# A change to a kernel

A Trainium2 kernel in raw Bass. Each change is traced through the code before it is run; then its result is given, and at the end why.

## The inputs

From the reference program:

~~~python
D_MODEL = 1024
BATCH = 1
SEQ = 512
DEPTH = 1
HEAD_DIM = 64
N_ATTN_HEADS = 8
ATTN_WIDTH = N_ATTN_HEADS * HEAD_DIM
N_SGU_GROUPS = 8
SGU_GROUP_DIM = 64
SGU_WIDTH = N_SGU_GROUPS * SGU_GROUP_DIM
MIX_WIDTH = ATTN_WIDTH + SGU_WIDTH
IN_WIDTH = 3 * ATTN_WIDTH + 2 * SGU_WIDTH
DILATION_PATTERNS = ((128, 1), (512, 4), (2048, 16))
SGU_CHUNK = 128
ROPE_THETA = 500000.0
ROT_DIM = HEAD_DIM // 4
N_GROUPS = 4
EXPERTS_PER_GROUP = 8
TOP_K = 2
EXPERT_FF = 256
LN_EPS = 1e-5
NEG_INF = -1e30
DEEPNORM_ALPHA = (2 * DEPTH) ** 0.25
DEEPNORM_BETA = (8 * DEPTH) ** -0.25
DEPTH_2 = 2
GRID_W = 64
CTX_LEN = 256
N_EVEN = (DEPTH_2 + 1) // 2
N_ODD = DEPTH_2 // 2
EPS = 1e-6
ROPE_BASE = 10000.0
CHUNK = 128
Q_BLOCK = 128
RET_HEADS = 8
RET_DK = 64
RET_DV = 64
RET_WIDTH = RET_HEADS * RET_DV
SSD_HEADS = 8
SSD_HEADDIM = 64
SSD_INNER = SSD_HEADS * SSD_HEADDIM
SSD_GROUPS = 2
SSD_STATE = 128
SSD_CONV = 5
CONV_CH = SSD_INNER + 2 * SSD_GROUPS * SSD_STATE
MLA_HEADS = 16
def setup_inputs(seed=0):
    out = dict(first_inputs(seed))
    for name, value in second_inputs(seed + 1).items():
        if name != "x":
            out[name + "_2"] = value
    return out
def setup_inputs(seed=0):
    import zlib
    import numpy as np
    out = dict(_drawn_inputs(seed))
    spreads = {}
    factors = {'sgu_ln_b': 7.937,
     'b_group': 8.0,
     'b_expert': 8.0,
     'ssd_conv_b_2': 6.224,
     'ssd_d_2': 8.0,
     'ssd_norm_w_2': 8.0,
     'ret_gn_w_2': 8.0,
     'mla_q_norm_w_2': 8.0,
     'mla_kv_norm_w_2': 8.0,
     'final_norm_w_2': 2.79}
    for name, (base, spread) in spreads.items():
        noise = np.random.default_rng([zlib.crc32(name.encode()), seed]).standard_normal(out[name].shape)
        drawn = base * np.exp(spread * noise) if base else spread * noise
        out[name] = jnp.asarray(drawn.astype(out[name].dtype))
    for name, factor in factors.items():
        out[name] = (out[name] * factor).astype(out[name].dtype)
    return out
~~~

## The kernel

This version passes the check below. Parts that the changes do not touch are left out, as marked.

~~~python
import numpy as np
import concourse.bass as bass
from concourse import mybir
P = 128
F32 = mybir.dt.float32
# ... lines 6 to 12 stand in the diff
S_, D = 512, 1024
FF = 2816
# ... lines 15 to 21 stand in the diff
    le = (i[:, None] <= i[None, :]).astype(np.float32)
    def axial(rot):
        n = rot // 4
        inv = np.float32(10000.0) ** (-np.arange(n, dtype=np.float32) / np.float32(n))
        row = np.repeat(np.arange(S_ // 64), 64).astype(np.float32)
# ... lines 27 to 32 left out
    inv = np.float32(500000.0) ** (-np.arange(0, 16, 2, dtype=np.float32) / np.float32(16))
    v = dict(ident=np.eye(P), ones=np.ones((P, P)), U=le, L=le.T, SL=(i[:, None] > i[None, :]),
             dm=i[None, :] - i[:, None],
# ... lines 36 to 41 stand in the diff
    d = t[:, None] - t[None, :]
    c = ((d >= 0) & (d <= 128)).astype(int) + ((d >= 0) & (d % 4 == 0)) + ((d >= 0) & (d % 16 == 0))
    lnc = 8.0 * np.array([-1e30, 0.0, np.log(2.0), np.log(3.0)], np.float32)[c]
    lnc = lnc.reshape(4, P, S_).transpose(1, 0, 2).reshape(P, 4 * S_)
# ... lines 46 to 60 stand in the diff
    xb_copy=("h1_T_copy", 8), cq_copy=("z_copy", 12), cqb_copy=("cq_copy", 4), ck_copy=("g_silu", 12), kp_copy=("conv_silu", 8),
    k_high=("conv_raw", 16), scaled=("cond", 1), o2_copy=("scaled", 4),
# ... lines 63 to 71 stand in the diff
    token_ids=("selected", 1), conv_w=("wsp_m", 1), log_a=("conv_w", 1), cums_used=("log_a", 1), neg_cum=("cums_used", 1))
class Lane:
    def __init__(self, e, own):
        self.e, self.own, self.passed, self.raised, self.tally, self.last = e, own, {}, {}, {}, None
    def wait_ge(self, sig, value):
        if value > 0 and sig.base + value > self.passed.get(sig.sem.name, 0):
            self.e.wait_ge(sig.sem, sig.base + value)
            self.passed[sig.sem.name] = sig.base + value
    def settle(self):
        if self.last:
            self.wait_ge(*self.last)
    def up(self, ins, sig):
        sig = sig or self.own
        assert sig.before is None or self.raised[sig.before[0]] == sig.before[1]
        n = self.raised[sig.name] = self.raised.get(sig.name, 0) + 1
        self.last = (sig, n)
        return ins.then_inc(sig.sem, 1)
    def tt(self, dst, a, b, op, inc=None):
        return self.up(self.e.tensor_tensor(dst, a, b, op), inc)
    def ts(self, dst, a, s1, s2, op0, op1=None, inc=None):
        if op1 is None:
            return self.up(self.e.tensor_scalar(dst, a, s1, None, op0), inc)
        return self.up(self.e.tensor_scalar(dst, a, s1, s2, op0, op1), inc)
    def stt(self, dst, a, s, b, op0, op1, inc=None):
        return self.up(self.e.scalar_tensor_tensor(dst, a, s, b, op0, op1), inc)
    def red(self, dst, a, op, neg=False, inc=None):
        return self.up(self.e.tensor_reduce(dst, a, AX, op, negate=neg), inc)
    def recip(self, dst, a, inc=None):
        return self.up(self.e.reciprocal(dst, a), inc)
    def copy(self, dst, src, inc=None):
        return self.up(self.e.tensor_copy(dst, src), inc)
    def fn(self, dst, src, f, inc=None, **kw):
        return self.up(self.e.activation(dst, src, f, **kw), inc)
    def cast(self, dst, src, inc=None):
        return self.up(self.e.copy(dst, src), inc)
    def mul(self, dst, src, by, inc=None):
        return self.up(self.e.mul(dst, src, by), inc)
    def acc(self, out, pairs, inc=None):
        for k, (l, r) in enumerate(pairs):
            ins = self.e.matmul(out, l, r, start=k == 0, stop=k == len(pairs) - 1)
        if inc:
            self.up(ins, inc)
    def each(self, outs, inc=None):
        for o, l, r in outs:
            ins = self.e.matmul(o, l, r, start=True, stop=True)
        if inc:
            self.up(ins, inc)
    def turns(self, pairs, ident, inc):
        for o, i_ in pairs:
            ins = self.e.transpose(o, i_, ident[0:i_.shape[0], 0:i_.shape[0]])
        self.up(ins, inc)
class Chain:
    def __init__(self, lane):
        self.lane = lane
    def tt(self, *a, **k):
        self.lane.settle()
        return self.lane.tt(*a, **k)
    def ts(self, *a, **k):
        self.lane.settle()
        return self.lane.ts(*a, **k)
    def stt(self, *a, **k):
        self.lane.settle()
        return self.lane.stt(*a, **k)
    def red(self, *a, **k):
        self.lane.settle()
        return self.lane.red(*a, **k)
# ... lines 138 to 140 left out
    def copy(self, *a, **k):
        self.lane.settle()
        return self.lane.copy(*a, **k)
# ... lines 144 to 146 left out
class Signal:
    def __init__(self, name, sem, base, before=None):
        self.name, self.sem, self.base, self.before = name, sem, base, before
class Sems:
    def __init__(self, nc, follows):
        self.nc, self.follows, self.had = nc, follows, {}
    def __call__(self, name):
        if name not in self.had:
            if name in self.follows:
                before, total = self.follows[name]
                sig = self(before)
                self.had[name] = Signal(name, sig.sem, sig.base + total, (before, total))
# ... lines 159 to 161 left out
def bc(ap, n):
    return ap.unsqueeze(2).to_broadcast([P, ap.shape[1], n])
# ... lines 164 to 170 left out
def program(nc, A, out):
    S = Sems(nc, FOLLOWS)
    base = (nc.sbuf_base + 31) // 32 * 32
    def at(name, col, cols, dt=F32):
        return nc.alloc_sbuf_tensor_at(name, [P, cols], dt, offset=base + 4 * col)
    PS = nc.alloc_psum_tensor("PS", [P, 4096], F32)
# ... lines 177 to 183 stand in the diff
    E0 = 18328
    AT, ATr = at("AT", E0, 6144), at("ATr", E0, 6144, F32R)
    MIX, MIXr = at("MIX", E0 + 6144, 6144), at("MIXr", E0 + 6144, 6144, F32R)
    R, X = at("R", E0 + 12288, 12288), at("X", E0 + 24576, 6144)
    Rr = at("Rr", E0 + 12288, 12288, F32R)
# ... lines 189 to 198 left out
    C, o = {}, 0
    for n, w in CONST:
        C[n] = con[:, o:o + w]
        o += w
    ident, ones, iot = C["ident"], C["ones"], C["iot"]
# ... lines 204 to 214 left out
    U = []
    def piece(src, freed, hi=None, pool=False):
        U.append(dict(src=src, k=src.shape[0] // P, n=src.shape[1], freed=freed, hi=hi, hi_free=None, ord=None, pool=pool))
# ... lines 218 to 240 left out
    W0 = A["ret_ssd_w_in_2"][0]
    WQK = len(U)
# ... lines 243 to 288 left out
    for hf in range(2):
# ... lines 290 to 313 left out
    def fetch(s, n, *after):
        u = U[n]
        if n >= 4:
            s.wait_ge(*U[n - 4]["freed"])
        for x in after:
            s.wait_ge(*x)
        s.e.dma_start(cut(u, u["raw"]), u["src"].rearrange("(k p) n -> p k n", p=P)).then_inc(S(f"piece{u['slot']}").sem, 16)
# ... lines 321 to 350 left out
        a.fn(dst, src, f, inc=S("val"), **kw)
# ... lines 352 to 364 left out
    def ln_dve(v, x, n, g, b, eps, scratch, inc):
        stat, mv, rs = scratch[:, 0:12], scratch[:, 12:14], scratch[:, 14:15]
# ... lines 367 to 377 left out
        c.tt(x, x, b, ALU.add, inc=inc)
# ... lines 379 to 396 left out
    def ada_pe(p, c):
        if c < 24:
            w, b, q = ada_weights(p, c), ada_bank(c // 12), c % 12
            p.wait_ge(S("bcol"), 1)
            for i in range(2):
                for j in range(4):
                    k = 2 * j + i
                    ins = p.e.matmul(PS[32 * j:32 * j + 32, 512 * b:512 * b + 512], cTv[:, k, 22 - 2 * q:54 - 2 * q], w[k // 4][:, k % 4, :],
# ... lines 405 to 425 left out
    cond = X[0:16, 0:128]
# ... lines 427 to 432 left out
    rows = X[:, 3072:4096]
# ... lines 434 to 436 left out
    def begin_sp(s):
        def tile(j):
            s.e.dma_start(hl[:, j, :], A["x"][0][128 * j:128 * j + 128, :]).then_inc(S(f"x_in{j}").sem, 16)
        s.e.dma_start(con[:, 0:128], A["con"][:, 0:128]).then_inc(S("ident").sem, 16)
        tile(0)
        fetch(s, 0)
# ... lines 443 to 449 stand in the diff
        for q in range(8):
            j, b = q // 2, q % 2
            p.wait_ge(S(f"x_in{j}"), 16)
            if q == 2:
                p.wait_ge(S("cond"), 1)
# ... lines 455 to 464 left out
        a.fn(cond, cond, ACT.Silu, inc=S("cond"))
# ... lines 466 to 490 left out
    def spatial_sp(s):
# ... lines 492 to 494 left out
        s.e.dma_start(rows[:, 0:512], row(A["sgu_ln_g"][0], 512)).then_inc(S("in1").sem, 16)
        s.e.dma_start(rows[:, 512:1024], row(A["sgu_ln_b"][0], 512)).then_inc(S("in1").sem, 16)
    def angles_dve(v):
# ... lines 498 to 501 left out
        magic, pi = 12582912.0, 3.1415925
# ... lines 503 to 533 left out
    def keep_busy(p, b, n):
        for _ in range(n):
            p.e.matmul(bk(b, 128), ident, ident, start=True, stop=True)
# ... lines 537 to 544 left out
    def proj1_pe(p):
        p.wait_ge(S("x_low"), 8)
        def turn(i):
            p.wait_ge(S("roped1"), i + 1)
            p.wait_ge(S("qkT_copy"), i - 1)
            x = tmp[i % 2]
            p.turns([(bk(6 + i % 2, 128, 128 * b), x[:, 128 * b:128 * b + 128]) for b in range(4)], ident, S("qk_T"))
        def spatial(t):
            p.wait_ge(S("vs_norm"), t + 1)
# ... lines 554 to 771 left out
    def out1_pe(p):
# ... lines 773 to 790 left out
        for c in range(2):
            w = [landed(p, W_O + 2 * c), landed(p, W_O + 2 * c + 1)]
            for t in range(4):
# ... lines 794 to 798 left out
                p.wait_ge(S("added1"), g - 2)
# ... lines 800 to 810 left out
    def out1_act(a):
        for k in range(4):
            a.wait_ge(S("mix_T"), k + 1)
# ... lines 814 to 825 left out
    def out1_dve(v):
# ... lines 827 to 831 left out
        for c in range(2):
            for t in range(4):
                g = 4 * c + t
                hv = hl[:, t, 512 * c:512 * c + 512]
                v.wait_ge(S("out1"), g + 1)
# ... lines 837 to 855 left out
    def out1_pool(g):
        gates_kept(g)
        for t in range(4):
            g.wait_ge(S("h1"), t + 1)
# ... lines 860 to 880 stand in the diff
        p.e.matmul(bk(0, 160), C["U"], AS5, start=True, stop=False)
        for q in range(4):
# ... lines 883 to 891 stand in the diff
        answer(a, dd, dd, ACT.Exp)
    def route_dve(v):
# ... lines 894 to 920 left out
        c.red(m2, v8(e2), ALU.max)
        first_of(o2, e2, m2)
        v.wait_ge(S("logit_m"), 4)
        v.up(v.e.memset(AS5[:, 128:160], 0.0), None)
# ... lines 925 to 976 stand in the diff
        c.recip(ps[:, 0:4], ps[:, 0:4])
        c.tt(dd, m2, m1, ALU.subtract, inc=S("arg"))
# ... lines 979 to 983 left out
    XSLOT = [(HIw[:, 0:2048], (S("proj1"), 40)), (HIw[:, 2048:4096], (S("proj1"), 40)), (gate[:, :], (S("ada_row"), 16)),
# ... lines 985 to 987 left out
    hg = [MIX[:, 4096:5120], MIX[:, 5120:6144], X[:, 0:1024]]
    yo = [MIX[:, 2048:3072], MIX[:, 3072:4096]]
    sil, ab, abT = ([MIX[:, a_ + 256 * j:a_ + 256 * j + 256] for j in range(2)] for a_ in (0, 512, 1024))
    aT = AT[:, :].rearrange("p (k t) -> p k t", k=8)
# ... lines 992 to 1056 stand in the diff
            g.up(g.e.memset(x, 0.0), None)
        g.wait_ge(S("token_ids"), 1)
        g.settle()
# ... lines 1060 to 1066 stand in the diff
            if j == 0:
                g.wait_ge(S("ada_add"), 2)
# ... lines 1069 to 1076 stand in the diff
                                       bounds_check=2 * S_ - 1, oob_is_err=False).then_inc(S(f"y_kept{q % 2}").sem, 16)
    def experts_pe(p):
        def rows(j):
            p.wait_ge(S(f"rows{j % 3}"), 16 * (j // 3 + 1))
            for b in range(2):
                p.wait_ge(S("rowsA"), j)
# ... lines 1083 to 1111 stand in the diff
            p.wait_ge(S("hid_T_copy"), j)
            p.turns([(bk(4, 128, 128 * f), ab[j % 2][:, 128 * f:128 * f + 128]) for f in range(2)], ident, S("hid_T"))
        def tail_half(q):
            p.wait_ge(S("normed"), q // 2 + 1)
# ... lines 1116 to 1152 stand in the diff
                a.wait_ge(S("h1_kept"), 64)
# ... lines 1154 to 1219 stand in the diff
        return x[:, 128 * k:128 * k + 128] if len(x.shape) == 2 else x[:, k, :]
# ... lines 1221 to 1272 left out
    w_v = [HIw[:, 2048 * b:2048 * b + 2048].rearrange("p (k n) -> p k n", k=4) for b in range(2)]
# ... lines 1274 to 1280 left out
    def qkv_pe(p):
        def project(i):
# ... lines 1283 to 1286 left out
            if w == "v":
                p.wait_ge(S("w_v"), 32)
# ... lines 1289 to 1294 left out
        def turn(i):
            m, x = T6.index(i), src6(i)
            p.wait_ge(*((S("roped6"), R6.index(i) + 1) if i in R6 else (S("proj6_copy"), i + 1)))
            p.wait_ge(S("qk6_copy"), m - 1)
# ... lines 1299 to 1339 left out
    def qkv_act(a):
        def copy(i):
            w, t = G6[i]
            a.wait_ge(S("proj6"), i + 1)
            if i == 0:
                a.wait_ge(S("down"), 2 * NTILE)
                a.wait_ge(S("normed_T"), 4)
            if w == "q":
                m = [j for j in T6 if G6[j][0] == "q" and G6[j][1] % 2 == t % 2 and j < i]
                if m:
                    a.wait_ge(S("qk6_T"), T6.index(m[-1]) + 1)
                a.cast(qtmp[t % 2], bk(i % 4), inc=S("proj6_copy"))
            elif w == "k":
                a.mul(rk[:, t, :], bk(i % 4), 0.125, inc=S("proj6_copy"))
            else:
                if t < 4:
                    a.wait_ge(S("combined"), 4)
                a.cast(rv[:, t, :], bk(i % 4), inc=S("proj6_copy"))
        def turned(i):
            m = T6.index(i)
            dst = (rqT, rkT)[G6[i][0] == "k"]
            t = G6[i][1]
            a.wait_ge(S("qk6_T"), m + 1)
            a.cast(dst[:, :, 128 * t:128 * t + 128], bk(4 + m % 2).rearrange("p (k t) -> p k t", k=4), inc=S("qk6_copy"))
# ... lines 1364 to 1468 left out
    def qkv_sp(s):
        for n in range(2, 4):
            fetch(s, WQK + n, (S("down"), 2 * NTILE))
# ... lines 1472 to 1479 stand in the diff
                g.e.dma_start(cmb[2 * (t % 2) + s_], yd[S_ * s_ + 128 * t:S_ * s_ + 128 * t + 128, :]).then_inc(S(f"gathered{t}").sem, 16)
        g.up(g.e.memset(MIX[:, 3712:3968], 0.0), None)
        g.wait_ge(S("h2"), 4)
        for dst, src in ((dl, row(A["ret_decay_logit_2"][0].rearrange("a h -> (a h)"), 16)),
# ... lines 1484 to 1488 left out
            g.e.dma_start(dst, src).then_inc(S("params").sem, 16)
# ... lines 1490 to 1499 left out
        for i, t in enumerate(YS):
            g.wait_ge(S("qk6_copy"), 8)
# ... lines 1502 to 1506 left out
            elif i >= 4:
                g.wait_ge(S("y_r"), (2, 3)[i - 4])
# ... lines 1509 to 1522 left out
        c.tt(u, x, u, ALU.min, inc=S("arg"))
        ask(v)
        c.ts(w, u, 1.0, None, ALU.add, inc=S("arg"))
# ... lines 1526 to 1538 left out
    def decay_dve(v):
# ... lines 1540 to 1548 left out
        for j in range(2):
            rs = slice(64 * j, 64 * j + 64)
# ... lines 1551 to 1570 left out
        a.fn(CUT, CUT, ACT.Exp, inc=S("val"))
# ... lines 1572 to 1580 left out
    RAW_AT, Y_AT = (3, 4), (2, 6)
    after_state = lambda e, n: [s[0:2] for s in STATES].index((e, n)) + 1
    Y_STATE = [{5: 0, 0: 1, 1: 2, 2: 3, 3: 4}, {4: 0, 3: 1, 2: 2, 1: 3, 0: 4}]
# ... lines 1584 to 1803 left out
        a.fn(ea, alog, ACT.Exp, inc=S("exp_a"))
        softplus_act(a, X[:, 5632:5728], X[:, 5728:5824], sm[:, 32:128])
        def turned(b):
            for j, (t0, nt) in enumerate(((0, 4), (4, 2))):
                to = xt[:, t0:t0 + nt, 128 * b:128 * b + 128] if b < 4 else bt[:, t0:t0 + nt, 128 * (b - 4):128 * (b - 4) + 128]
                a.wait_ge(S("xb_T"), 2 * b + j + 1)
                a.cast(to, bk(4 + j, 128 * nt).rearrange("p (t d) -> p t d", t=nt), inc=S("xb_copy"))
# ... lines 1811 to 2097 left out
        v.tt(y, y, SZ[ON[m]], ALU.mult, inc=S("z_gated"))
# ... lines 2099 to 2245 left out
                def down(n, n_dn, part, start, stop):
                    t, c = n // 2, n % 2
                    cs, cc = slice(128 * t, 128 * t + 128), slice(512 * c, 512 * c + 512)
                    terms = three([(acv[gs[i] % 2][0][:, f, cs], acv[gs[i] % 2][1][:, f, cs]) for i in part for f in range(2)],
                                  [(ws[i][0][:, f, cc], ws[i][1][:, f, cc]) for i in part for f in range(2)])
                    for i, (a_, b_) in enumerate(terms):
                        ins = p.e.matmul(bk(4 + n_dn % 3), a_, b_, start=start and i == 0, stop=stop and i == len(terms) - 1)
                    if stop:
                        p.up(ins, S(f"down{l}"))
# ... lines 2255 to 2697 left out
        hf, x = g // 4, 2 * (g % 4)
# ... lines 2699 to 2708 left out
        hf, x = g // 4, 2 * (g % 4)
# ... lines 2710 to 2720 left out
        hf, t = m // 6, m % 6
# ... lines 2722 to 2838 left out
        def turned(n):
            t = units[n - 2][1]
            a.wait_ge(S("p2_T"), 2 * (n - 2) + 1)
            a.wait_ge(S("o2"), units[n - 2][0])
            a.cast(pTm[:, 0:4, 128 * t:128 * t + 128], bk(4).rearrange("p (b q) -> p b q", b=4), inc=S("pT_act"))
# ... lines 2844 to 2977 left out
    nothing = lambda x, t: None
    def last_act(a, t):
        a.wait_ge(S("down_add1"), DOWN_AT[1][8] + 2 * t + 2)
# ... lines 2981 to 2986 left out
    def last_pool(g):
        g.wait_ge(S("outp1"), 8)
# ... lines 2989 to 3062 left out
    def sync(e):
# ... lines 3064 to 3066 left out
        for n in range(2, WQK):
# ... lines 3068 to 3073 left out
            if n == 6:
# ... lines 3075 to 3083 stand in the diff
            if n == RWO + 1:
                fetch(s, n, (S("z_gated"), 3))
            elif n in (RET + 2, RET + 3):
                fetch(s, n, (S("y_r"), 6))
# ... lines 3088 to 3116 left out
~~~

## The check

Each version is built for the chip and then run in the instruction-level simulator with its race detector on. The run must end, and the outputs must be finite and agree with the reference within bounds. A version can fail by a data race, a semaphore race, a deadlock, NaN or inf, wrong values, a read of memory that it has not written, or a refusal by the build. The simulator fills memory that was never written with NaN and refuses most reads of bytes that still belong to an earlier tile.

## Change 1, to the kernel above

~~~diff
--- before.py
+++ after.py
@@ -6,7 +6,7 @@
 F32R = mybir.dt.float32r
 I32 = mybir.dt.int32
 U32 = mybir.dt.uint32
-NTILE = 24
+NTILE = 16
 ALU = mybir.AluOpType
 ACT = mybir.ActivationFunctionType
 AX = mybir.AxisListType.X
@@ -15,7 +15,7 @@
 ALPHA = 2.0 ** 0.25
 EPS1, EPS2 = 1e-5, 1e-6
 CONST = [("ident", 128), ("ones", 128), ("U", 128), ("L", 128), ("SL", 128), ("dm", 128),
-         ("jp1", 1), ("rj", 1), ("invf", 8), ("rank4", 4), ("rank8", 8), ("iot", 128), ("tid", 4),
+         ("jp1", 1), ("rj", 1), ("invf", 8), ("rank4", 4), ("rank8", 8), ("iot", 128), ("tid", 4), ("hh", 32),
          ("cosR", 128), ("sinR", 128), ("cosM", 64), ("sinM", 64)]
 def constants():
     i = np.arange(P)
@@ -36,6 +36,7 @@
              jp1=(i + 1)[:, None], rj=(P - i)[:, None], invf=np.tile(inv, (P, 1)),
              rank4=np.tile(4 - np.arange(4), (P, 1)), rank8=np.tile(8 - np.arange(8), (P, 1)),
              iot=np.tile(i, (P, 1)), tid=i[:, None] + P * np.arange(4)[None, :],
+             hh=np.tile(8 * (np.arange(32) // 4) + np.arange(32) % 4, (P, 1)),
              cosR=cR, sinR=sR, cosM=cM, sinM=sM)
     pack = np.concatenate([np.asarray(v[n], np.float32) for n, _ in CONST], 1)
     t = np.arange(S_)
@@ -46,15 +47,15 @@
     return np.ascontiguousarray(pack), np.ascontiguousarray(lnc)
 FOLLOWS = dict(
     score2=("score", 32), o2=("o", 4), p2_T=("prob_T", 32), qk6_T=("qk_T", 8), k_nope=("qk6_T", 12), kv_s=("kv_r", 6),
-    y_s=("y_r", 6), sc_s=("raw_r", 6), outp0=("out1", 8), outp1=("outp0", 12), gu0=("up", 24),
-    gu1=("gu0", 88), down0=("down", 48), down1=("down0", 72), mixed_T=("mix_T", 4), conv_in=("gproj", 12), zproj=("conv_in", 16),
+    y_s=("y_r", 6), sc_s=("raw_r", 6), outp0=("out1", 8), outp1=("outp0", 12), gu0=("up", 32),
+    gu1=("gu0", 88), down0=("down", 32), down1=("down0", 72), mixed_T=("mix_T", 4), conv_in=("gproj", 12), zproj=("conv_in", 16),
     q_pe=("cq_b", 4), q_nope=("ckv", 6), v_m=("zproj", 12), q_pe_T=("mixed_T", 16), k_pe_T=("cq_T", 8), xb_T=("h1_T", 8), cq_T=("xb_T", 12), linv=("wsp_T", 3), ck_T=("linv", 4),
     cum_s=("spatial", 4), o_high=("kp_copy", 1), o_low=("skip", 6), gate_T=("ada_T", 2), crow=("gate_copy", 1), shifted=("crow", 2), cum_all0=("gathered0", 32), cum_all1=("gathered1", 32), in3=("in1", 80),
     cum_kept=("gate_kept", 128), gate_copy=("ada_copy", 2), row_ids=("ranks", 1), cums=("row_ids", 1),
     conv_w_T=("cond_T", 1), norm_w_T=("conv_w_T", 1), cq_a=("dt_raw", 2), kpe=("logit_m", 4), rows_T=("x_T", 8), proj6=("proj1", 40),
     exp2=("exp1", 32), pT_act=("prob_T_copy", 32),
     a_high=("x_high", 8), a_high0=("a_high", 8), a_high1=("a_high0", 6),
-    gu_silu0=("silu", 24), gu_silu1=("gu_silu0", 44), ac_high0=("rowsA", 24), ac_high1=("ac_high0", 11), qk6_copy=("qkT_copy", 8),
+    gu_silu0=("silu", 16), gu_silu1=("gu_silu0", 44), ac_high0=("rowsA", 16), ac_high1=("ac_high0", 11), qk6_copy=("qkT_copy", 8),
     q_high=("qk6_copy", 12), proj6_copy=("act1", 16), q_pe_copy=("proj6_copy", 18),
     q_pe_high=("cqb_copy", 4), k_pe_high=("ck_copy", 6), v_take=("kp_raw", 2), cq_high=("xb_copy", 12), ck_high=("z_silu", 6),
     pe_high=("mixed_T_copy", 16), weighted_a=("expanded", 10), wq_high=("sq_z", 6), kv_high=("decay_exp", 6), mixed_T_copy=("mix_T_copy", 4),
@@ -63,9 +64,9 @@
     a_low=("x_low", 8), a_low0=("a_low", 8), a_low1=("a_low0", 6), inverse1=("v_copy", 4), q_low=("inverse1", 4), linv_copy=("roped1", 8), roped6=("linv_copy", 4), q_rope=("roped6", 8),
     mixer_s=("mixer_r", 6), state_s=("state_r", 10),
     gated_r=("gated", 4), y_sum_s=("gated_r", 6), z_gated=("y_sum_s", 6), v_mid=("combined", 4), gated_out0=("z_gated", 6),
-    gated_out1=("gated_out0", 12), res_add0=("added1", 8), res_add1=("res_add0", 12), gu_mul0=("hidden", 24), gu_mul1=("gu_mul0", 44),
-    ac_low0=("rowsD", 24), ac_low1=("ac_low0", 11), down_mul0=("y_copy0", 24), down_mul1=("down_mul0", 72),
-    down_add1=("down_add0", 72), ssd_norm=("vs_norm", 4), cq_norm=("ssd_norm", 6), ck_norm=("cq_norm", 4), prob2=("ck_norm", 6), k_low=("hid_T_copy", 24),
+    gated_out1=("gated_out0", 12), res_add0=("added1", 8), res_add1=("res_add0", 12), gu_mul0=("hidden", 16), gu_mul1=("gu_mul0", 44),
+    ac_low0=("rowsD", 16), ac_low1=("ac_low0", 11), down_mul0=("y_copy0", 16), down_mul1=("down_mul0", 72),
+    down_add1=("down_add0", 72), ssd_norm=("vs_norm", 4), cq_norm=("ssd_norm", 6), ck_norm=("cq_norm", 4), prob2=("ck_norm", 6), k_low=("hid_T_copy", 16),
     k_pe_low=("mixer_s", 6), cq_low=("inter_used_s", 10), ck_low=("state_s", 10), pe_low=("dt_mask", 6), wq_low=("q_decayed", 6),
     kv_low=("zeros", 3), low_p=("cleared", 2),
     pT_dve=("masked", 32), q_pe_low=("conv", 8), h2=("h1", 4), result=("h2", 4), combined=("logit", 4), selected=("chosen", 1),
@@ -177,7 +178,7 @@
     def bk(i, n=512, at_=0):
         return PS[:, 512 * i + at_:512 * i + at_ + n]
     H, H_r = at("H", 0, 6144), at("Hr", 0, 6144, F32R)
-    con, ada = at("con", 6144, 1306), at("ada", 7584, 192)
+    con, ada = at("con", 6144, 1338), at("ada", 7584, 192)
     gate, sm = at("gate", 7792, 2048), at("sm", 9840, 292)
     ring, rest = at("ring", 10136, 8192), at("rest", 10136, 8192, F32R)
     gate_r = at("gater", 7792, 2048, F32R)
@@ -443,7 +444,7 @@
         for j in range(1, 4):
             tile(j)
         fetch(s, 1)
-        s.e.dma_start(con[:, 128:1306], A["con"][:, 128:1306]).then_inc(S("in").sem, 16)
+        s.e.dma_start(con[:, 128:1338], A["con"][:, 128:1338]).then_inc(S("in").sem, 16)
         ada_fetch(s, 0)
     def begin_pe(p):
         p.wait_ge(S("ident"), 16)
@@ -860,21 +861,18 @@
             g.e.dma_start(h1d[128 * t:128 * t + 128, :], hl[:, t, :]).then_inc(S("h1_kept").sem, 16)
     wgu_all = A["w_gate_up"][0].rearrange("g e (k p) n -> (g e) p k n", p=P)
     wd_all = A["w_down"][0].rearrange("g e (k p) n -> (g e) p k n", p=P)
-    NFIX, NMORE = 16, 15
-    MORE_AT = NFIX
-    eji = sm[:, 0:32].bitcast(I32)
-    idx = sm[:, 224:272].bitcast(U32)
-    tidx, didx = idx[:, 0:24], idx[:, 24:48]
+    eji = sm[:, 0:64].bitcast(I32)
+    idx = sm[:, 224:256].bitcast(U32)
+    tidx, didx = idx[:, 0:16], idx[:, 16:32]
     rt0 = X[:, 5264:6144]
     gm, ge, oh, ky, km, ps = (rt0[:, 16 * j:16 * j + 16] for j in range(6))
     w1c, w2c, dd = km[:, 8:12], km[:, 12:16], gm[:, 12:16]
     A1, A2, AS = (MIX[:, 128 * j:128 * j + 128] for j in range(3))
     AS5 = MIX[:, 256:416]
-    ASE, MW, PP = (MIX[:, 128 * j + 32:128 * j + 160] for j in range(3, 6))
     v32 = lambda a: a.rearrange("p (t n) -> p t n", t=4)
     at_row = MIX[:, 960:1984].rearrange("p (n i) -> p n i", n=8)
-    of_tile = rt0[:, 448:832].rearrange("p (n j c) -> p n j c", n=8, j=2)
-    sel = [(MIX[:, 960 + 128 * n:1088 + 128 * n], rt0[:, 448 + 48 * n:496 + 48 * n]) for n in range(8)]
+    of_tile = rt0[:, 448:704].rearrange("p (n j c) -> p n j c", n=8, j=2)
+    sel = [(MIX[:, 960 + 128 * n:1088 + 128 * n], rt0[:, 448 + 32 * n:480 + 32 * n]) for n in range(8)]
     def route_pe(p):
         p.wait_ge(S("chosen"), 1)
         tile = lambda q, n: v32(AS)[:, q, :].unsqueeze(1).to_broadcast([P, n, 32])
@@ -883,9 +881,9 @@
             ins = p.e.matmul(bk(0, 160).rearrange("p (t n) -> p t n", t=5)[:, q + 1:5, :], ones, tile(q, 4 - q),
                              start=False, stop=q == 3)
         p.up(ins, S("ranks"))
-        keep_busy(p, 7, 29)
+        keep_busy(p, 7, 38)
         p.wait_ge(S("selected"), 1)
-        p.acc(bk(1, 48), sel, inc=S("row_ids"))
+        p.acc(bk(1, 32), sel, inc=S("row_ids"))
         keep_busy(p, 7, 22)
     def route_act(a):
         answer(a, ge, ge, ACT.Exp)
@@ -925,52 +923,77 @@
         c.tt(v4d(A1), ohb, v8(o1).unsqueeze(2).to_broadcast([P, 4, 4, 8]), ALU.mult)
         c.tt(v4d(A2), ohb, v8(o2).unsqueeze(2).to_broadcast([P, 4, 4, 8]), ALU.mult)
         c.tt(AS, A1, A2, ALU.add, inc=S("chosen"))
-        pad = [MIX[:, 800 + 48 * j:848 + 48 * j] for j in range(2)]
-        less, place = MIX[:, 1984:2000], MIX[:, 2000:2032]
+        pad = [MIX[:, 416 + 96 * j:512 + 96 * j].rearrange("p (s n) -> p s n", s=2) for j in range(2)]
+        RV, freecode = MIX[:, 608:640], MIX[:, 640:672]
+        comb = MIX[:, 672:800]
+        small = [MIX[:, 800 + 8 * j:808 + 8 * j] for j in range(12)]
+        less = MIX[:, 1984:2000]
         for x in pad:
-            v.up(v.e.memset(x[:, 0:16], 0.0), None)
-        c.ts(place, iot[:, 0:32], -1.0, 2.0 * MORE_AT - 1.0, ALU.mult, ALU.add)
-        c.stt(v32(ASE), iot[:, 0:32].unsqueeze(1).to_broadcast([P, 4, 32]), -64.0, v32(AS), ALU.mult, ALU.add)
+            v.up(v.e.memset(x[:, :, 0:16], 0.0), None)
         for j in range(4):
             c.ts(less[:, 4 * j:4 * j + 4], C["tid"], 4096.0 - (S_ if j == 3 else 0.0), None, ALU.subtract)
         magic = 12582912.0
-        tl = pad[0][:, 16:48]
+        spill, free = pad[0][:, 0, 16:48], pad[0][:, 1, 16:48]
         v.wait_ge(S("ranks"), 1)
-        c.ts(tl, bk(0, 32, 128), 32.5, 1.0 / 64, ALU.subtract, ALU.mult)
-        c.ts(tl, tl, magic, None, ALU.add)
-        c.ts(tl, tl, magic, 0.0, ALU.subtract, ALU.max)
+        c.ts(spill, bk(0, 32, 128), 48.5, 1.0 / 32, ALU.subtract, ALU.mult)
+        v.ts(free, bk(0, 32, 128), 32.5, None, ALU.is_lt)
+        c.ts(spill, spill, magic, None, ALU.add)
+        c.ts(spill, spill, magic, 0.0, ALU.subtract, ALU.max)
+        v.copy(freecode, free)
         for j, sh in enumerate((1, 2, 4, 8, 16)):
             src, dst = pad[j % 2], pad[1 - j % 2]
-            c.tt(dst[:, 16:48], src[:, 16:48], src[:, 16 - sh:48 - sh], ALU.add)
-        incl, before = pad[1][:, 16:48], pad[1][:, 15:47]
-        c.tt(place, place, before, ALU.add)
-        c.ts(MW, bk(0, 128), 64.0, 64.0, ALU.is_gt, ALU.mult)
-        c.tt(v32(MW), v32(MW), place.unsqueeze(1).to_broadcast([P, 4, 32]), ALU.mult)
-        c.tt(PP, bk(0, 128), ASE, ALU.subtract)
-        c.tt(PP, PP, MW, ALU.add)
-        both = MIX[:, 2624:2880].rearrange("p (s n) -> p s n", s=2)
-        pos, jc, pc = MIX[:, 928:936], MIX[:, 936:944], MIX[:, 944:952]
-        c.tt(both, MIX[:, 0:256].rearrange("p (s n) -> p s n", s=2), PP.unsqueeze(1).to_broadcast([P, 2, 128]), ALU.mult)
-        c.red(pos, MIX[:, 2624:2880].rearrange("p (n e) -> p n e", e=32), ALU.add)
+            c.tt(dst[:, :, 16:48], src[:, :, 16:48], src[:, :, 16 - sh:48 - sh], ALU.add)
+        incl, before, taken = pad[1][:, 0, 16:48], pad[1][:, 0, 15:47], pad[1][:, 1, 16:48]
+        c.stt(RV, before, 64.0, C["hh"], ALU.mult, ALU.add)
+        v.tt(freecode, freecode, taken, ALU.mult)
+        c.ts(RV, RV, 512.0, -1.0, ALU.mult, ALU.add)
+        c.tt(v32(comb), bk(0, 128).rearrange("p (t n) -> p t n", t=4), RV.unsqueeze(1).to_broadcast([P, 4, 32]), ALU.add)
+        both = MIX[:, 3072:3328].rearrange("p (s n) -> p s n", s=2)
+        code, x0, x1, x2, sub, sp, k1, hf, pos, jc, pc, h8 = small
+        c.tt(both, MIX[:, 0:256].rearrange("p (s n) -> p s n", s=2), comb.unsqueeze(1).to_broadcast([P, 2, 128]), ALU.mult)
+        c.red(code, MIX[:, 3072:3328].rearrange("p (n e) -> p n e", e=32), ALU.add)
+        for x, n in ((x0, 32768), (x1, 512), (x2, 32)):
+            v.settle() if n == 32768 else None
+            v.ts(x, code, 1.0 / n, 0.5 / n - 0.5, ALU.mult, ALU.add)
+        x012 = MIX[:, 808:832]
+        c.ts(x012, x012, magic, None, ALU.add)
+        c.ts(x012, x012, magic, None, ALU.subtract)
+        c.stt(sub, x1, -16.0, x2, ALU.mult, ALU.add)
+        v.stt(h8, x0, -64.0, x1, ALU.mult, ALU.add)
+        v.stt(pc, x2, -32.0, code, ALU.mult, ALU.add)
+        c.ts(sp, sub, 1.5, None, ALU.is_gt)
+        v.tt(k1, x0, sub, ALU.add)
+        v.ts(pos, sub, 1.0, 128.0, ALU.min, ALU.mult)
+        c.tt(k1, k1, sp, ALU.mult)
+        v.tt(pc, pc, pos, ALU.add)
+        v.tt(sp, sp, h8, ALU.mult)
+        hot = MIX[:, 3328:3584].rearrange("p (n e) -> p n e", e=32)
+        c.stt(hot, freecode.unsqueeze(1).to_broadcast([P, 8, 32]), 1.0, bc(k1, 32), ALU.add, ALU.is_equal)
+        v.tt(h8, h8, sp, ALU.subtract)
+        c.tt(hot, hot, C["hh"].unsqueeze(1).to_broadcast([P, 8, 32]), ALU.mult)
+        c.red(hf, hot, ALU.add)
+        c.tt(h8, h8, hf, ALU.add)
+        c.stt(pos, h8, 32.0, pc, ALU.mult, ALU.add)
         c.ts(jc, pos, 1.0 / 128, -0.498, ALU.mult, ALU.add)
         c.ts(jc, jc, magic, None, ALU.add)
         c.ts(jc, jc, magic, None, ALU.subtract)
         c.stt(pc, jc, -128.0, pos, ALU.mult, ALU.add)
-        c.tt(of_tile[:, :, 0, :], iot[:, 0:24].unsqueeze(1).to_broadcast([P, 8, 24]), bc(jc, 24), ALU.is_equal)
+        c.tt(of_tile[:, :, 0, :], iot[:, 0:16].unsqueeze(1).to_broadcast([P, 8, 16]), bc(jc, 16), ALU.is_equal)
         v.tt(at_row, iot.unsqueeze(1).to_broadcast([P, 8, P]), bc(pc, P), ALU.is_equal)
         v.settle()
-        v.tt(of_tile[:, :, 1, :], of_tile[:, :, 0, :], bc(less[:, 8:16], 24), ALU.mult)
-        c.tt(of_tile[:, :, 0, :], of_tile[:, :, 0, :], bc(less[:, 0:8], 24), ALU.mult, inc=S("selected"))
-        cmpv = MIX[:, 2048:2560].rearrange("p (j e) -> p j e", e=32)
-        ejf, is_ = MIX[:, 2560:2576], MIX[:, 2576:2592]
-        v.tt(cmpv, incl.unsqueeze(1).to_broadcast([P, 16, 32]), bc(iot[:, 0:16], 32), ALU.is_le)
+        v.tt(of_tile[:, :, 1, :], of_tile[:, :, 0, :], bc(less[:, 8:16], 16), ALU.mult)
+        c.tt(of_tile[:, :, 0, :], of_tile[:, :, 0, :], bc(less[:, 0:8], 16), ALU.mult, inc=S("selected"))
+        cmpv = MIX[:, 2048:3072].rearrange("p (f e) -> p f e", e=32)
+        ejf, is_ = MIX[:, 3584:3616], MIX[:, 3616:3648]
+        v.tt(cmpv, incl.unsqueeze(1).to_broadcast([P, 32, 32]), bc(freecode, 32), ALU.is_lt)
         c.red(ejf, cmpv, ALU.add)
-        c.ts(is_, ejf, 32.0, None, ALU.is_lt)
-        c.copy(eji[:, 16:32], is_)
+        c.ts(is_, ejf, 31.5, None, ALU.is_lt)
+        c.stt(is_, freecode, 0.5, is_, ALU.is_gt, ALU.mult)
+        c.copy(eji[:, 32:64], is_)
         c.ts(ejf, ejf, 31.0, None, ALU.min)
-        c.copy(eji[:, 0:16], ejf, inc=S("expert_ids"))
+        c.copy(eji[:, 0:32], ejf, inc=S("expert_ids"))
         v.wait_ge(S("row_ids"), 1)
-        v.ts(idx, bk(1, 48), 4096.0, None, ALU.add, inc=S("token_ids"))
+        v.ts(idx, bk(1, 32), 4096.0, None, ALU.add, inc=S("token_ids"))
         c.tt(v4(ge), gl, b4(gm[:, 0:4], 4), ALU.subtract, inc=S("arg"))
         ask(v)
         c.red(ps[:, 0:4], v4(ge), ALU.add)
@@ -992,65 +1015,37 @@
     hgT = [aT[:, :, 128 * j:128 * j + 128] for j in range(2)]
     hnb0 = [aT[:, :, 256 + 128 * j:384 + 128 * j] for j in range(2)]
     hnb6 = [MIX[:, 2688:3712], MIX[:, 1152:2176]]
-    TILES = [x for i in range(8) for x in (2 * i, 2 * i + 1, MORE_AT + i)]
-    at_tile = {n: j for j, n in enumerate(TILES)}
-    def expert_slot(n, r):
-        return XSLOT[6 * (n % 2) + r if n < MORE_AT else 12 + r % 2][0]
-    def more_ready(n, third_):
-        return S("w_more"), 32 * (3 * (n - MORE_AT) + third_ + 1)
-    def expert_piece(s, n, r):
-        half = r // 2
-        if n < 2:
-            s.wait_ge(*XSLOT[6 * n + r][1])
-        elif r < 4:
-            s.wait_ge(S("up"), at_tile[n - 2] + 1)
+    NG = 8
+    SLOTS = XSLOT[0:9] + [XSLOT[12], XSLOT[13], XSLOT[9], XSLOT[10], XSLOT[11]]
+    NS = len(SLOTS)
+    FIRST = [0, 1, 2, 3, 4, 5, 6, 7, 8, 12, 13, 9, 10, 11]
+    def expert_slot(g, third, c):
+        return SLOTS[(12 * g + 4 * third + c) % NS][0].rearrange("p (k n) -> p k n", k=2 if third == 2 else 4)
+    def expert_rows(third, e):
+        return wd_all[e] if third == 2 else wgu_all[e][:, 4 * third:4 * third + 4, :]
+    def own_done(g, third):
+        return (S("down"), 4 * g + 4) if third == 2 else (S("up"), 4 * g + 3 + third)
+    def first_done(g, third):
+        return (S("down"), 4 * g + 2) if third == 2 else (S("up"), 4 * g + 1 + third)
+    def home_ready(g, third):
+        return S(f"w_home{third}{g % 2}"), 64 * (g // 2 + 1)
+    def spill_ready(g, third):
+        return S(f"w_spill{third}"), 64 * (g + 1)
+    def expert_piece(s, m):
+        g, third, c = m // 12, m % 12 // 4, m % 4
+        if m in FIRST:
+            s.wait_ge(*SLOTS[m % NS][1])
         else:
-            s.wait_ge(S("down"), 2 * at_tile[n - 2] + 2)
-        w = (wd_all if half == 2 else wgu_all)[2 * n + r % 2]
-        sig = S(f"w_down{n % 2}") if half == 2 else S(f"w_up{n % 2}")
-        s.e.dma_start(expert_slot(n, r).rearrange("p (k n) -> p k n", k=2 if half == 2 else 4),
-                      w if half == 2 else w[:, 4 * half:4 * half + 4, :]).then_inc(sig.sem, 16)
-    def more_pieces(s, n, third_):
-        if third_ == 1:
-            s.wait_ge(S("up_half"), n - MORE_AT + 1)
-        elif third_ == 2:
-            s.wait_ge(S("up"), at_tile[n] + 1)
-        elif n > MORE_AT:
-            s.wait_ge(S("down"), 2 * at_tile[n - 1] + 2)
-        else:
-            s.wait_ge(*XSLOT[12][1])
-            s.wait_ge(S("expert_ids"), 1)
-        for e in range(2):
-            o = 2 * (n - MORE_AT) + e
-            if third_ == 0:
-                MORE[o] = (s.e.value_load(eji[0:1, o:o + 1], min_val=0, max_val=31),
-                           s.e.value_load(eji[0:1, 16 + o:17 + o], min_val=0, max_val=1))
-            w = (wd_all if third_ == 2 else wgu_all)[bass.ds(MORE[o][0], 1)]
-            w = w if third_ == 2 else w[:, :, 4 * third_:4 * third_ + 4, :]
-            s.e.dma_start(expert_slot(n, e).rearrange("p (k n) -> p k n", k=2 if third_ == 2 else 4),
-                          w.rearrange("o p k n -> (o p) k n"), cond=MORE[o][1]).then_inc(S("w_more").sem, 16)
-    MORE = {}
+            s.wait_ge(*own_done((m - NS) // 12, (m - NS) % 12 // 4))
+        s.e.dma_start(expert_slot(g, third, c), expert_rows(third, 4 * g + c)).then_inc(S(f"w_home{third}{g % 2}").sem, 16)
     def experts_sp(s):
-        def some(n, rs):
-            if n < MORE_AT:
-                for r in rs:
-                    expert_piece(s, n, r)
-        for i in range(8):
-            n = MORE_AT + i
-            some(2 * i + 2, range(4))
-            more_pieces(s, n, 0)
-            some(2 * i + 3, range(4))
-            some(2 * i + 2, range(4, 6))
-            if i == 7:
-                s.wait_ge(S("up"), at_tile[14] + 1)
-                for b in range(2):
-                    s.e.dma_start(w_v[b], W0[512 * b:512 * b + 512, 1024:1536].rearrange("(k p) n -> p k n", p=P)).then_inc(S("w_v").sem, 16)
-            more_pieces(s, n, 1)
-            some(2 * i + 3, range(4, 6))
-            if i == 7:
-                for b in range(2):
-                    fetch(s, WQK + b, (S("down"), 2 * at_tile[15] + 2))
-            more_pieces(s, n, 2)
+        for m in range(NS, 12 * NG):
+            expert_piece(s, m)
+        s.wait_ge(*own_done(7, 0))
+        for b in range(2):
+            s.e.dma_start(w_v[b], W0[512 * b:512 * b + 512, 1024:1536].rearrange("(k p) n -> p k n", p=P)).then_inc(S("w_v").sem, 16)
+        for b in range(2):
+            fetch(s, WQK + b, own_done(6, 2))
     def experts_pool(g):
         g.wait_ge(S("logit"), 4)
         for x in hg:
@@ -1060,7 +1055,7 @@
         g.wait_ge(S("h1_kept"), 64)
         for j in range(NTILE + 5):
             if j < NTILE:
-                n = TILES[j]
+                n = j
                 g.wait_ge(S("rows_T"), 2 * (j - 2))
                 g.e.indirect_dma_start(hg[j % 3], None, h1d, bass.IndirectOffsetOnAxis(tidx[:, n:n + 1], 0),
                                        bounds_check=S_ - 1, oob_is_err=False).then_inc(S(f"rows{j % 3}").sem, 16)
@@ -1069,8 +1064,7 @@
                 g.wait_ge(S("gate_kept"), 128)
                 g.e.dma_start(ht[:, 4:6, :], A["ctx_2"][0].rearrange("(t p) d -> p t d", p=P)).then_inc(S("ctx").sem, 16)
             if j >= 5:
-                q = j - 5
-                n = TILES[q]
+                q = n = j - 5
                 g.wait_ge(S("y_copy0"), q + 1)
                 g.wait_ge(S("y_copy1"), q + 1)
                 g.e.indirect_dma_start(yd, bass.IndirectOffsetOnAxis(didx[:, n:n + 1], 0), yo[q % 2], None,
@@ -1083,29 +1077,24 @@
                 p.wait_ge(S("rowsD"), j)
                 p.turns([(bk(b, 128, 128 * k), hg[j % 3][:, 128 * (4 * b + k):128 * (4 * b + k) + 128]) for k in range(4)],
                         ident, S("rows_T"))
-        def up(j, ks):
-            n = TILES[j]
-            for k in ks:
-                for e in range(2):
-                    w = expert_slot(n, 2 * (k // 4) + e).rearrange("p (k n) -> p k n", k=4)
-                    ins = p.e.matmul(PS[64 * e:64 * e + 64, 512 * (2 + j % 2):512 * (3 + j % 2)],
-                                     hgT[j % 2][:, k, 64 * e:64 * e + 64], w[:, k % 4, :], start=k == 0, stop=k == 7)
-            if ks[-1] == 7:
-                p.up(ins, S("up"))
-            elif n >= MORE_AT:
-                p.up(ins, S("up_half"))
+        def up(j, third):
+            g, b = j // 2, 2 + j % 2
+            p.wait_ge(*(spill_ready if j % 2 else home_ready)(g, third))
+            for k in range(4):
+                for c in range(4):
+                    ins = p.e.matmul(PS[32 * c:32 * c + 32, 512 * b:512 * b + 512], hgT[j % 2][:, 4 * third + k, 32 * c:32 * c + 32],
+                                     expert_slot(g, third, c)[:, k, :], start=third == 0 and k == 0, stop=third == 1 and k == 3)
+            p.up(ins, S("up"))
         def down(j):
-            n = TILES[j]
+            g = j // 2
             p.wait_ge(S("hid_T_copy"), j + 1)
-            p.wait_ge(*(more_ready(n, 2) if n >= MORE_AT else (S(f"w_down{n % 2}"), 32 * (n // 2 + 1))))
-            w = [expert_slot(n, 4 + e).rearrange("p (k n) -> p k n", k=2) for e in range(2)]
-            for c in range(2):
-                p.wait_ge(S(f"y_copy{c}"), j)
+            p.wait_ge(*(spill_ready if j % 2 else home_ready)(g, 2))
+            for h in range(2):
+                p.wait_ge(S(f"y_copy{h}"), j)
                 for f in range(2):
-                    for e in range(2):
-                        ins = p.e.matmul(PS[64 * e:64 * e + 64, 512 * (5 + c):512 * (6 + c)],
-                                         abT[j % 2][:, 128 * f + 64 * e:128 * f + 64 * e + 64], w[e][:, f, 512 * c:512 * c + 512],
-                                         start=f == 0, stop=f == 1)
+                    for c in range(4):
+                        ins = p.e.matmul(PS[32 * c:32 * c + 32, 512 * (5 + h):512 * (6 + h)], abT[j % 2][:, 128 * f + 32 * c:128 * f + 32 * c + 32],
+                                         expert_slot(g, 2, c)[:, f, 512 * h:512 * h + 512], start=f == 0, stop=f == 1)
                 p.up(ins, S("down"))
         def hidden(j):
             p.wait_ge(S("hidden"), j + 1)
@@ -1116,37 +1105,39 @@
             p.wait_ge(S("tail_dve"), 4 * ((q + 1) // 2))
             p.wait_ge(S("tail_act"), 4 * (q // 2))
             p.turns([(bk(7, 128, 128 * i), blk(hnb0[q // 2], 4 * (q % 2) + i)) for i in range(4)], ident, S("normed_T"))
+        def idle(n):
+            for _ in range(n):
+                p.e.matmul(bk(4, 128, 256), ident, ident, start=True, stop=True)
         p.wait_ge(S("ada_add"), 2)
         rows(0)
-        for j in range(NTILE + 1):
-            n = TILES[j] if j < NTILE else 0
-            late = j and TILES[j - 1] >= MORE_AT
-            if j < NTILE:
-                p.wait_ge(S("rowsA"), j + 1)
-                p.wait_ge(S("rowsD"), j + 1)
-                p.wait_ge(S("hidden"), j - 1)
-                if n < MORE_AT:
-                    p.wait_ge(S(f"w_up{n % 2}"), 64 * (n // 2 + 1))
-                    up(j, range(4))
-                    if late:
-                        hidden(j - 1)
-                    up(j, range(4, 8))
-                else:
-                    p.wait_ge(*more_ready(n, 0))
-                    up(j, range(4))
-            elif late:
-                hidden(j - 1)
-            if j + 1 < NTILE:
-                rows(j + 1)
-            if j in (8, 9, 10, 11):
-                tail_half(j - 8)
-            if j:
-                down(j - 1)
-            if n >= MORE_AT:
-                p.wait_ge(*more_ready(n, 1))
-                up(j, range(4, 8))
-            elif j < NTILE:
-                hidden(j)
+        rows(1)
+        for g in range(NG):
+            p.wait_ge(S("rowsA"), 2 * g + 1)
+            p.wait_ge(S("rowsD"), 2 * g + 1)
+            p.wait_ge(S("hidden"), 2 * g - 1)
+            idle(5 if g else 0)
+            up(2 * g, 0)
+            if g:
+                hidden(2 * g - 1)
+                down(2 * g - 1)
+            idle(5 if g > 1 else 0)
+            up(2 * g, 1)
+            p.wait_ge(S("rowsA"), 2 * g + 2)
+            p.wait_ge(S("rowsD"), 2 * g + 2)
+            p.wait_ge(S("hidden"), 2 * g)
+            up(2 * g + 1, 0)
+            if g + 1 < NG:
+                rows(2 * g + 2)
+            if 3 <= g < 7:
+                tail_half(g - 3)
+            hidden(2 * g)
+            idle(5 if g else 0)
+            down(2 * g)
+            up(2 * g + 1, 1)
+            if g + 1 < NG:
+                rows(2 * g + 3)
+        hidden(2 * NG - 1)
+        down(2 * NG - 1)
     def experts_act(a):
         for t in range(4):
             if t == 0:
@@ -1154,66 +1145,90 @@
             a.mul(hl[:, t, :], hl[:, t, :], ALPHA, inc=S("scaled"))
         def rows(j):
             a.wait_ge(S("rows_T"), 2 * j + 1)
-            a.wait_ge(S("up"), j - 1)
+            a.wait_ge(S("up"), 2 * j - 2)
             a.cast(hgT[j % 2][:, 0:4, :], bk(0).rearrange("p (k t) -> p k t", k=4), inc=S("rowsA"))
         def silu(j):
-            a.wait_ge(S("up"), j + 1)
+            a.wait_ge(S("up"), 2 * j + 2)
             a.wait_ge(S("hidden"), j - 1)
             a.fn(sil[j % 2], bk(2 + j % 2, 256), ACT.Silu, inc=S("silu"))
+        def y(j):
+            a.wait_ge(S("down"), 2 * j + 2)
+            a.wait_ge(S(f"y_kept{j % 2}"), 16 * (j // 2))
+            a.cast(yo[j % 2][:, 512:1024], bk(6), inc=S("y_copy1"))
+        def spill_ids(g):
+            if g == 0:
+                a.wait_ge(S("expert_ids"), 1)
+            return [(a.e.value_load(eji[0:1, 4 * g + c:4 * g + c + 1], min_val=0, max_val=31),
+                     a.e.value_load(eji[0:1, 32 + 4 * g + c:33 + 4 * g + c], min_val=0, max_val=1)) for c in range(4)]
+        def spill(g, third):
+            a.wait_ge(*first_done(g, third))
+            for c, (e, is_) in enumerate(ids):
+                w = wd_all[bass.ds(e, 1)] if third == 2 else wgu_all[bass.ds(e, 1)][:, :, 4 * third:4 * third + 4, :]
+                a.e.dma_start(expert_slot(g, third, c), w.rearrange("o p k n -> (o p) k n"), cond=is_).then_inc(S(f"w_spill{third}").sem, 16)
+        ids = spill_ids(0)
         rows(0)
-        for j in range(NTILE + 1):
-            more = j < NTILE and TILES[j] >= MORE_AT
-            if j < NTILE and not more:
-                silu(j)
-            if j + 1 < NTILE:
-                rows(j + 1)
-            if j:
-                q = j - 1
-                a.wait_ge(S("down"), 2 * q + 2)
-                a.wait_ge(S(f"y_kept{q % 2}"), 16 * (q // 2))
-                a.cast(yo[q % 2][:, 512:1024], bk(6), inc=S("y_copy1"))
-            if more:
-                silu(j)
-            if j == 6:
+        rows(1)
+        for g in range(NG):
+            spill(g, 0)
+            if g:
+                y(2 * g - 1)
+            silu(2 * g)
+            spill(g, 1)
+            if g + 1 < NG:
+                rows(2 * g + 2)
+            y(2 * g)
+            spill(g, 2)
+            silu(2 * g + 1)
+            if g + 1 < NG:
+                rows(2 * g + 3)
+                ids = spill_ids(g + 1)
+            if g == 2:
                 a.wait_ge(S("ctx"), 16)
                 for t in (4, 5):
                     head_act(a, t, hnb0[t % 2])
-            if j in (9, 11):
-                t = 4 + j // 11
+            if g in (4, 6):
+                t = 2 + g // 2
                 tail_act(a, 7, aT[:, :, 128 * t:128 * t + 128], 0, 0, 1, t)
+        y(2 * NG - 1)
     def experts_dve(v):
         def rows(j):
             v.wait_ge(S("rows_T"), 2 * j + 2)
-            v.wait_ge(S("up"), j - 1)
+            v.wait_ge(S("up"), 2 * j - 2)
             v.copy(hgT[j % 2][:, 4:8, :], bk(1).rearrange("p (k t) -> p k t", k=4), inc=S("rowsD"))
         def hidden(j):
             v.wait_ge(S("silu"), j + 1)
             v.wait_ge(S("hid_T"), j - 1)
             v.tt(ab[j % 2], sil[j % 2], bk(2 + j % 2, 256, 256), ALU.mult, inc=S("hidden"))
+        def turned(j):
+            v.wait_ge(S("hid_T"), j + 1)
+            v.wait_ge(S("down"), 2 * (j - 1))
+            v.copy(abT[j % 2], bk(4, 256), inc=S("hid_T_copy"))
+        def y(j):
+            v.wait_ge(S("down"), 2 * j + 1)
+            v.wait_ge(S(f"y_kept{j % 2}"), 16 * (j // 2))
+            v.copy(yo[j % 2][:, 0:512], bk(5), inc=S("y_copy0"))
         rows(0)
-        for j in range(NTILE + 1):
-            more = j < NTILE and TILES[j] >= MORE_AT
-            if j < NTILE and not more:
-                hidden(j)
-            if j + 1 < NTILE:
-                rows(j + 1)
-            if j:
-                q = j - 1
-                v.wait_ge(S("down"), 2 * q + 1)
-                v.wait_ge(S(f"y_kept{q % 2}"), 16 * (q // 2))
-                v.copy(yo[q % 2][:, 0:512], bk(5), inc=S("y_copy0"))
-            if more:
-                hidden(j)
-            if j < NTILE:
-                v.wait_ge(S("hid_T"), j + 1)
-                v.wait_ge(S("down"), 2 * (j - 1))
-                v.copy(abT[j % 2], bk(4, 256), inc=S("hid_T_copy"))
-            if j == 6:
+        rows(1)
+        for g in range(NG):
+            if g:
+                turned(2 * g - 1)
+                y(2 * g - 1)
+            hidden(2 * g)
+            if g + 1 < NG:
+                rows(2 * g + 2)
+            turned(2 * g)
+            y(2 * g)
+            hidden(2 * g + 1)
+            if g + 1 < NG:
+                rows(2 * g + 3)
+            if g == 2:
                 for t in (4, 5):
                     head_dve(v, t, hnb0[t % 2])
-            if j in (8, 10):
-                t = 4 + j // 10
+            if g in (3, 5):
+                t = 4 + g // 5
                 tail_dve(v, 7, aT[:, :, 128 * t:128 * t + 128], 0, 0, 1, t)
+        turned(2 * NG - 1)
+        y(2 * NG - 1)
     def like(x, y):
         return x if len(y.shape) == 2 else x.rearrange("p (k t) -> p k t", k=8)
     def blk(x, k):
@@ -1472,8 +1487,8 @@
     def qkv_pool(g):
         for t in range(4):
             if t == 0:
-                g.wait_ge(S("y_kept0"), 16 * 12)
-                g.wait_ge(S("y_kept1"), 16 * 12)
+                g.wait_ge(S("y_kept0"), 16 * 8)
+                g.wait_ge(S("y_kept1"), 16 * 8)
                 g.wait_ge(S("down"), 2 * NTILE)
             g.wait_ge(S("combined"), t - 1)
             for s_ in range(2):
@@ -3075,9 +3090,8 @@
                 spatial_sp(s)
             if n == W_O + 1:
                 out1_sp(s)
-        for n, rs in ((0, range(6)), (1, (0, 1, 2, 4, 5, 3))):
-            for r in rs:
-                expert_piece(s, n, r)
+        for m in FIRST:
+            expert_piece(s, m)
         experts_sp(s)
         qkv_sp(s)
         for n in range(DT, len(U)):
~~~

### Trace

**1. Hunks.**
- NTILE 24→16; constant `hh` (32 columns); `con` 1306→1338 and its DMA.
- FOLLOWS: up 32, down 32, silu, rowsA, rowsD, hidden, y_copy0, hid_T_copy 16.
- `eji` sm[0:64], `idx` sm[224:256], `of_tile` and `sel` 32 wide; `row_ids` into bk(1,32).
- route_dve: new scratch in MIX 416:896, 2048:3648; home/spill position arithmetic.
- Weights: a ring of 14 SLOTS; `w_home*` from SP, `w_spill*` from ACT with `value_load` and `cond`.
- PE: four 32-partition column tiles, `idle` into bk(4) column 256, new loop order.
- ACT and DVE loops reordered; y_kept 16*8; FIRST.

**2. Constants and counts.** 5·128 after ident's 128, then 1+1+8+4+8+128+4+32+384: total 1338. `con` ends at 7482 < 7584. `up` is raised twice per tile (32), `down` twice (32), the others 16. y_kept: 8 scatters per parity = 128. All agree.

**3. Ring, SP against PE.** Piece m uses slot m%14 and waits `own_done` of m−14.
- PE order in group g: up(2g,0)=4g+1, up(2g,1)=4g+2, up(2g+1,0)=4g+3, down(2g), up(2g+1,1)=4g+4; down(2g+1) runs in g+1 after up(2g+2,0), raising down to 4g+4. This matches `own_done` and `first_done`.
- up(2g+2,0) needs m=12g+12..15: previous users are (g−1, third 2), down 4g, met inside g; and (g, third 0), up 4g+3, met.
- (g+1, third 1), m=12g+16..19: previous users need up 4g+3 and 4g+4, met.
- (g+1, third 2), m=12g+20..23: up 4g+4 and down 4g+4; down(2g+1) precedes down(2g+2). No cycle.
- w_home sharing: g+2's DMAs on one semaphore wait on g or g+1 PE progress that follows PE's wait for g. Closed.
- w_v lands in HIw = SLOTS 0,1. m=84,85 (g7, third 0) are slots 0,1, freed by `own_done(7, 0)` = up 31. The WQK fetches wait down 28, and slots 12,13 last hold m=82,83 (g6, third 2). Which slots are the ring is left out.

**4. Spill on ACT.** spill(g,0) waits up 4g+1; PE's up(2g,0) needs only rows already copied. down(2g−1) needs y_copy1 ≥ 2g−1, which is y(2g−2) from g−1. spill(g,1) waits up 4g+2, before rows(2g+2), whose PE transpose follows up(2g+1,0), which needs only spill(g,0). spill(g,2) waits down 4g+2; down(2g) needs y_copy1 ≥ 2g = y(2g−1), issued earlier. silu(2g+1) follows up 4g+4, which needs spill(g,1). No cycle. Could spill(g+1,t) fill the count of `w_spill` early? It waits on PE work after PE's wait for g; it cannot. The Trainium skill, "DMA: Bandwidth & Descriptors", states ACT issues hardware-generated DMAs as SP does; about `value_load` registers on ACT (64 loads in all, 8 live) the Trainium skill does not say.

**5. Bank 4: does `idle` collide with `turned`?** The Trainium skill, "PSUM — Partial Sum Buffer", states that two engines on one bank and quadrant collide even at disjoint columns. DVE reads bk(4,256) in turned(j) and raises hid_T_copy j+1.
- First idle of g: last hidden was hidden(2g−2); down(2g−2) waited hid_T_copy 2g−1. Ordered.
- Second idle: follows down(2g−1), which waited hid_T_copy 2g. Ordered.
- Third: `hidden(2 * g)` then `idle(5 if g else 0)` then `down(2 * g)`. hidden(2g) raises hid_T=2g+1 on its transpose. DVE turned(2g) waits `hid_T` 2g+1 and `down` 2(2g−1), already met, and reads bank 4 columns 0:256 on all partitions. The five idle matmuls write bank 4 columns 256:384 right after that transpose. The `hid_T_copy` wait comes only inside down(2g), after them.
For g=1..7 the TensorE write and the VectorE read of one bank are unordered: addresses are disjoint, bank and quadrants are the same. The old code had no PE write into bank 4 in this window; in `route_pe`, `keep_busy` used bank 7.

**6. Other PSUM banks.** rows(j) waits rowsA and rowsD ≥ j before banks 0/1. up(2g,0) writes bank 2 after hidden 2g−1; up(2g+1,0) writes bank 3 after hidden 2g. Banks 5/6 are guarded by y_copy. Column groups sit in separate quadrants, each starting its own accumulation. tail_half(g−3) for q=0..3: DVE tail at g=3 and 5, ACT at g=4 and 6; q=1 (g=4) needs tail_dve 4 from DVE's g=3. DVE reaches it after rows(9), which PE issues in g=3. q=2 needs tail_act 4 from ACT's end of g=4, which needs only PE's g=4. Bodies of the tail functions are left out.

**7. hgT reuse.** rows(j) copies wait up 2j−2, the end of tile j−2's reads. For j=2g+2 that is 4g+2, met. Pool gathers j wait rows_T 2(j−2); the scatter q=j−5 waits y_copy q+1; PE rows(j) for j ≤ q+5 must not be needed by y(q): y(2g−1) follows PE's rows(2g+1), whose gather precedes scatter 2g−4. y(j) waits scatter j−2, issued after gather j+3, which waits rows_T 2(j+1): rows(j) only. Closed.

**8. DVE neighbours.** `c.*` settles on the latest count, which covers all earlier ones.
- `v.ts(free…)` is independent of `spill`; `v.copy(freecode, free)` follows settles past it.
- `v.tt(freecode, freecode, taken)` follows `c.stt(RV)`'s settle over the last scan.
- `v.tt(k1, x0, sub)` follows the settle of `c.ts(sp…)`, covering sub, h8, pc.
- `v.tt(sp, sp, h8)` overwrites sp, read two instructions earlier by `c.tt(k1, k1, sp)`, with no wait.
- `v.tt(h8, h8, sp)` follows a settle. Pad columns 0:16 are set by memset; 16:48 of `pad[0]` are written before the scan.

**9. Values.** Spill count round((n−48.5)/32) is 0 up to 64 tokens, 1 for 65..96. Ranks 0..63 go home over both tiles, sub 0/1; an expert with ≤32 tokens frees its odd-tile slot. code stays below 2^24. With 1024 picks over 32 experts, whether spills exceed free slots depends on data; it cannot be settled here.

**10. Weighing.** No deadlock or count mismatch was found. The third `idle` writes bank 4 while DVE's turned(2g) may read it, with no semaphore between them, on every group from 1. If the detector tracked addresses only, the version would probably pass. The forecast is a PSUM bank conflict.

Verdict before the run: it fails with a data race (chance of passing: 35 in 100).

### Result

The version failed with a data race.

~~~text
PsumBankConflict: PSUM bank conflict (core 0): DVE READ(PS) and the earlier PE WRITE(PS) both use PSUM bank 4, partitions 0-31, and nothing orders them: the earlier instruction is PE instruction #1426 and engine DVE is only synchronized with PE instructions through #1421.
Prior Instruction I-1773 :  PE Matmult out=[dt.float32@PS_set+2304:[[4096, 128], [1, 128]]] in=[dt.float32@con_51_set:[[1338, 128], [1, 128]], dt.float32@con_51_set:[[1338, 128], [1, 128]]] start_tensor_calc=True stop_tensor_calc=True tile_size=(128, 128) tile_position=(0, 0) 
Current Instruction I-16403 : DVE TensorCopy wait:S[s_hid_T]>=3 out=[dt.float32@MIX_60_set+1024:[[6144, 128], [1, 256]]] in=[dt.float32@PS_set+2048:[[4096, 128], [1, 256]]]  update:S[s_hid_T_copy]++1
~~~

## Trying a fix

Step 5 found this fault in its third case. The `hid_T` count of 3 makes the reader `turned(2)`, so g=1. Its read at PS+2048 and the `idle` write at PS+2304 share bank 4; the five matmuls after transpose #1421 end at #1426. Running them before `hidden(2 * g)` puts them ahead of that signal.

~~~diff
--- before.py
+++ after.py
@@ -1131,6 +1131,6 @@
             if 3 <= g < 7:
                 tail_half(g - 3)
+            idle(5 if g else 0)
             hidden(2 * g)
-            idle(5 if g else 0)
             down(2 * g)
             up(2 * g + 1, 1)
~~~

Before the moved matmuls, `down(2 * g - 1)` has waited for `hid_T_copy` 2g, so the previous read of bank 4 is over; the next read waits for the transposes behind them. The first two `idle` calls already stand after such waits. No count changes and no wait is added, so no cycle arises. What remains is a second fault that this one hid: spill placement, the scratch in `sm`, or the early loads into slots whose bounds are left out. Chance of passing: 77 in 100.

The patched version passed the check.

The run confirms that the third `idle` was the fault and that its new place is ordered; the patched version was not run on a chip. The patch cures: filler count and bank stay, and no wait is added. It gives up the filler between the transposes and PE's wait for `hid_T_copy`. Another place is in front of `down(2 * g)`, behind an explicit wait for `hid_T_copy` 2g+1. Naming slots and `sm` as remaining risks guessed at left-out lines.

## Why change 1 failed

The rule is the one that step 5 takes from "PSUM — Partial Sum Buffer": two engines must not use one bank and quadrant unordered, even at disjoint columns. That page states that on the chip an overlap raises a collision error and colliding reads return wrong data, so a chip is exposed too (not run). Before the change PE wrote nothing to bank 4 between the transposes of `hidden` and the `hid_T_copy` wait at the head of `down`.

The trace in hindsight. Step 5 decided it, with the right pair. Step 7 has one false phrase: "PE rows(j) for j ≤ q+5 must not be needed by y(q)". Gathers up to q+5 are issued before scatter q, so y(q) may need them. Only rows past q+5 must not be needed, and y(q) follows rows(q+2) at most, so the step's conclusion stands. "y(2g−1) follows PE's rows(2g+1), whose gather precedes scatter 2g−4" holds: PE issues rows(2g+1) before down(2g−1), and gather 2g+1 is issued in the same loop trip as, and before, scatter 2g−4. The clause "waits rows_T 2(j+1): rows(j) only" holds too, read as rows(0) to rows(j) and nothing later. Step 4 says too little in two places. `up(2 * g, 0)` waits for its home pieces and for `hidden` 2g−1 besides the rows, and `up(2 * g + 1, 0)` waits for its rows and for `hidden` 2g besides spill(g,0). These waits are met by work that comes earlier in the order, so its conclusion stands. Step 9 is false where it says that spills against free slots cannot be settled. An expert with s spills has at least 32s+33 picks, and any other expert that frees no slot has at least 33. With S spills and F free slots, 1024 picks give 32S + 33(32−F) ≤ 1024. So S is below F for F up to 31, and S is 0 for F = 32: the free slots always suffice. Steps 3 (ring slots) and 6 (tail bodies) rested on left-out lines. The `sp` overwrite of step 8, ACT's `value_load` and the placement arithmetic are untouched by the patch, and the patched version passed; this settles them for the simulator only.

To carry over. When filler matmuls are added between a PE instruction that raises a semaphore and PE's later wait for the consumer, check which PSUM bank they write: unused columns of the bank that the consumer reads still conflict where both touch the same quadrant.
